# A change to a kernel

A Trainium2 kernel in raw Bass for eight cores. Each change is traced through the code before it is run; then its result is given, and at the end why.

## The inputs

From the reference program:

~~~python
D_MODEL = 1024
BATCH = 8
SEQ = 2048
DEPTH = 2
DEC_BATCH = 128
DEC_SEQ = 8
PAST_LEN = 16384
PAGE_SIZE = 128
MIX_WIDTH = D_MODEL
POOL_WIDTH = MIX_WIDTH // 2
CONV_WIDTH = MIX_WIDTH - POOL_WIDTH
POOL_WINDOWS = (2, 4, 8, 16)
N_POOL_GROUPS = len(POOL_WINDOWS)
POOL_GC = POOL_WIDTH // N_POOL_GROUPS
POOL_BUF = max(POOL_WINDOWS) - 1
CONV_K = 3
CONV_BUF = CONV_K - 1
N_CONV_HEADS = 8
D_FF = 4 * D_MODEL
PLE_DIM = 256
IN_COLS = POOL_WIDTH + 3 * CONV_WIDTH
EPS = 1e-6
kernel_name = "hybrid_pool_shortconv_decoder_step"
def setup_inputs(seed: int = 0) -> dict:
    key = jax.random.key(seed)
    ks = jax.random.split(key, 24)
    n = lambda k, s, sc=1.0: jax.random.normal(k, s, jnp.float32) * sc
    return {
        "x_prompt": n(ks[0], (BATCH, SEQ, D_MODEL)),
        "x_sample": n(ks[1], (DEC_BATCH, DEC_SEQ, D_MODEL)),
        "state_pool": n(ks[2], (DEPTH, DEC_BATCH, POOL_BUF, POOL_WIDTH)),
        "state_conv": n(ks[3], (DEPTH, DEC_BATCH, CONV_BUF, CONV_WIDTH)),
        "p_prompt": n(ks[4], (DEPTH, BATCH, SEQ, PLE_DIM)),
        "p_sample": n(ks[5], (DEPTH, DEC_BATCH, DEC_SEQ, PLE_DIM)),
        "norm_mix": 1.0 + n(ks[6], (DEPTH, D_MODEL), 0.05),
        "w_in": n(ks[7], (DEPTH, D_MODEL, IN_COLS), D_MODEL ** -0.5),
        "pool_w": n(ks[8], (DEPTH, N_POOL_GROUPS, POOL_GC, POOL_GC), POOL_GC ** -0.5),
        "pool_scale": 1.0 + n(ks[9], (DEPTH, POOL_WIDTH), 0.1),
        "conv_w": n(ks[10], (DEPTH, CONV_K, CONV_WIDTH), CONV_K ** -0.5),
        "conv_b": n(ks[11], (DEPTH, CONV_WIDTH), 0.02),
        "w_out": n(ks[12], (DEPTH, MIX_WIDTH, D_MODEL), MIX_WIDTH ** -0.5),
        "norm_mlp": 1.0 + n(ks[13], (DEPTH, D_MODEL), 0.05),
        "w_up": n(ks[14], (DEPTH, D_MODEL, D_FF), D_MODEL ** -0.5),
        "w_down": n(ks[15], (DEPTH, D_FF, D_MODEL), D_FF ** -0.5),
        "norm_ple": 1.0 + n(ks[16], (DEPTH, D_MODEL), 0.05),
        "w_ple_gate": n(ks[17], (DEPTH, D_MODEL, D_MODEL), D_MODEL ** -0.5),
        "w_ple_proj": n(ks[18], (DEPTH, PLE_DIM, D_MODEL), PLE_DIM ** -0.5),
        "norm_f": 1.0 + n(ks[19], (D_MODEL,), 0.05),
    }
~~~

## The kernel

This version passes the check below. Parts that the changes do not touch are left out, as marked.

~~~python
import numpy as np
from contextlib import ExitStack
import concourse.bass as bass
import concourse.mybir as mybir
from concourse.bass_utils import run_bass_kernel_spmd
F32 = mybir.dt.float32
BF16 = mybir.dt.bfloat16
AF = mybir.ActivationFunctionType
ALU = mybir.AluOpType
NCORES = 8
D = 1024
KT = 8
SEQ = 2048
NS = 128
NSEQ = 16
DSEQ = 8
DEPTH = 2
DFF = 4096
PLE = 256
EPS = 1e-6
POOL_BUF = 15
CONV_BUF = 2
HE = POOL_BUF + 1
ER = POOL_BUF + DSEQ
CR = CONV_BUF + DSEQ
TW = [512, 512, 512, 512, 128]
TOFF = [0, 512, 1024, 1536, 2048]
NTOK = SEQ + NS
NT = 5
SMP = 4
NSLOT = 9
V_NMIX, V_NMLP, V_NPLE, V_NF, V_PSC, V_CW, V_CB = 0, 16, 32, 48, 56, 64, 88
NVEC = 96
PARTS = ("u", "c", "v", "b")
def in_groups(l):
    return [[0, SMP], [1], [2], [3]] if l == 0 else [[0], [1, SMP], [2], [3]]
def in_halves(l):
    return [1] if l == 0 else [0, 1]
def by_tile():
    return [(c, t) for grp in ([0, SMP], [1], [2], [3]) for c in range(KT) for t in grp]
def by_column():
    return [(c, t) for c in range(KT) for t in range(NT)]
def up_order(q):
    if q:
        return by_column()
    return [(c, t) for wave in ([0, SMP, 1], [2], [3]) for c in range(4) for t in wave] + \
           [(c, t) for c in range(4, KT) for t in range(NT)]
def down_order(q):
    return by_tile() if q == 3 else by_column()
def gate_order(l):
    alone = lambda t: [(c, t) for c in range(KT)]
    if l == DEPTH - 1:
        return [u for t in range(NT) for u in alone(t)]
    woven = []
    for c in range(4):
        woven += [(c, 1), (2 * c, SMP), (2 * c + 1, SMP)]
    return alone(0) + woven + alone(1)[4:] + alone(2) + alone(3)
def arrival():
    order = []
    for k in range(KT):
        order += [(0, k), (1, k)]
        if k >= 2:
            order += [(2, i) for i in (range(3) if k == 2 else [k])]
    return order + [(3, k) for k in range(KT)]
def on_pool(c, t):
    return t != SMP and c % 2 == 0
def weight_blocks():
    out = []
    for l in range(DEPTH):
        for half in range(2):
            out += [("in", l, part * 2 + half) for part in (0, 2, 3, 1)]
        out += [("out", l, i) for i in range(4)]
        for q in range(4):
            out += [("up", l, q * 4 + i) for i in range(4)] + [("down", l, q * 4 + i) for i in range(4)]
        out += [("ple", l, 0)] + [("gate", l, i) for i in range(4)]
    return out
BLOCKS = weight_blocks()
BLOCK_NO = {b: i for i, b in enumerate(BLOCKS)}
def block_of(key):
    kind, l = key[0], key[1]
    if kind == "in":
        part, g = key[2], key[3]
        return ("in", l, {"u": 0, "b": 1, "c": 2, "v": 3}[part] * 2 + g // 2)
    if kind in ("up", "down"):
        return (kind, l, key[2] * 4 + key[3] // 2)
    if kind == "ple":
        return ("ple", l, 0)
    return (kind, l, key[2] // 2)
def gathers(nm):
    return nm[2] != SMP and nm[:2] != ("mix", 0) and nm != ("fin", DEPTH - 1, 3)
def reduced(nm):
    return nm[2] == SMP and nm[0] != "fin" and nm[:2] != ("mix", 0)
class Plan:
    def __init__(self):
        self.now, self.later, self.n = 0.0, [], 0
        self.bank, self.prior, self.held = {}, {}, set()
        self.next_bank, self.occupant = 0, [None] * 8
        self.steps = {}
        self.at = None
        self.slot, self.loads, self.slot_user, self.free = {}, {}, [None] * NSLOT, [True] * NSLOT
        self.before_load = {}
        self.issued, self.limit = 4, 4
        self.sums, self.rooted, self.waiting = {}, {}, {}
        self.lay_out()
    def take_bank(self, key, hold=False):
        while self.next_bank in self.held:
            self.next_bank = (self.next_bank + 1) % 8
        b = self.next_bank
        self.next_bank = (b + 1) % 8
        self.bank[key], self.prior[key], self.occupant[b] = b, self.occupant[b], key
        if hold:
            self.held.add(b)
        if key[0] in ("in", "out", "up", "down", "gate", "ple"):
            self.slot_user[self.slot[block_of(key)]] = key
        return b
    def more(self, limit=None):
        if limit is not None:
            self.limit = limit
        while self.issued < min(self.limit, len(BLOCKS)) and any(self.free):
            s = self.free.index(True)
            blk = BLOCKS[self.issued]
            self.slot[blk], self.free[s] = s, False
            self.before_load[blk] = self.slot_user[s]
            self.loads.setdefault(self.at, []).append(blk)
            self.issued += 1
    def done_with(self, *blks):
        for blk in blks:
            self.free[self.slot[blk]] = True
            self.more()
    def put(self, *step):
        self.steps.setdefault(self.at, []).append(step)
    def after(self, ahead, fn):
        self.n += 1
        self.later.append((self.now + ahead, self.n, fn))
    def advance(self, by):
        to = self.now + by
        while self.later:
            it = min(self.later, key=lambda z: z[:2])
            if it[0] > to:
                break
            self.later.remove(it)
            self.now = it[0]
            it[2]()
        self.now = to
    def drain(self):
        while self.later:
            it = min(self.later, key=lambda z: z[:2])
            self.later.remove(it)
            self.now = max(self.now, it[0])
            it[2]()
    def unit(self, key, t, n=KT):
        self.at = key
        self.advance(n * (TW[t] / 2400.0 + 0.0025))
    def follow(self, nm, k, wait, lag, pace, gap=1.5, then=None, head=None, slow=0.0):
        t = nm[2]
        gathered = gathers(nm)
        def square():
            self.put("sq", nm, k)
            if reduced(nm):
                if k == KT - 1:
                    self.after(0.3, reduce)
            elif gathered:
                self.after(0.3, add)
            else:
                self.after(lag, lambda: stat(k))
        def add():
            self.put("add", nm, k)
            if k == KT - 1:
                self.after(8.7 + slow, lambda: stat(None))
        def reduce():
            self.put("sum", nm)
            self.after(lag - 0.3, lambda: stat(None))
        def applies(ahead):
            def one(i):
                self.put("apply", nm, i)
                if i == KT - 1:
                    b = self.bank[("stat", nm)]
                    self.after(9.0, lambda: self.held.discard(b))
                    if then:
                        self.put("store", t)
            for i in range(KT):
                self.after(ahead + i * pace, lambda i=i: one(i))
        def stat(k):
            if ("stat", nm) not in self.bank:
                self.take_bank(("stat", nm), hold=True)
            self.put("stat", nm, k)
            self.sums[nm] = self.sums.get(nm, 0) + 1
            if self.sums[nm] < (1 if gathered or reduced(nm) else KT):
                return
            if head:
                assert head not in self.rooted
                self.waiting.setdefault(head, []).append((nm, applies))
                return
            others = self.waiting.get(nm, [])
            self.rooted[nm] = [nm] + [o for o, _ in others]
            self.put("root", nm)
            applies(gap)
            for _, other in others:
                other(gap + KT * pace)
        self.after(wait, square)
    def lay_out(self):
        for i in range(4):
# ... lines 203 to 218 left out
        self.at = "end"
# ... lines 220 to 223 left out
        def tell(p, g, t):
            self.unit(("in", 0, p, g, t), t)
        def root_bank(t):
            take(("stat", ("mix", 0, t)), hold=True)
        def applied(t):
            b = self.bank[("stat", ("mix", 0, t))]
            self.after(9.0, lambda: self.held.discard(b))
# ... lines 231 to 284 left out
        self.at = ("in", 0, "b", 1, 3)
# ... lines 286 to 302 left out
    def folds(self, l):
        def one(i):
            for gp in range(2):
                self.take_bank(("fold", l, i, gp))
                self.put("fold", l, i, gp)
        for i in range(4):
            self.after(2.0 + 2.5 * i, lambda i=i: one(i))
    def res_stage(self, kind, l, q, order, norm, pace3):
        for c, t in order:
            key = (kind, l, c, t) if q is None else (kind, l, q, c, t)
            self.take_bank(key)
            self.follow((norm, l, t), c, 0.0, 5.0, pace3 if t == 3 else 1.0)
            self.unit(key, t)
            if t == 3 and c % 2:
                self.done_with(block_of(key))
    def up_stage(self, l, q):
        for c, t in up_order(q):
            key = ("up", l, q, c, t)
            self.take_bank(key)
            self.unit(key, t)
            if q == 0 and (c, t) == (3, 3):
                self.done_with(("up", l, 0), ("up", l, 1))
            elif t == SMP and c % 2 and (q or c > 3):
                self.done_with(block_of(key))
    def gate_stage(self, l):
        last = l == DEPTH - 1
        for c, t in gate_order(l):
            nm = ("fin", l, t) if last else ("mix", l + 1, t)
            self.take_bank(("gate", l, c, t))
            self.take_bank(("ple", l, c, t))
            if last:
                self.follow(nm, c, 3.0, 4.5, 0.9 if t in (3, SMP) else 2.0, then="store")
            else:
                pace = 0.9 if t == SMP else 2.4 if t == 3 else 2.0
                self.follow(nm, c, 3.0, 4.5, pace, gap=10.0 if t == 3 else 1.5, head=("mix", l + 1, 1) if t == SMP else None,
                            slow=3.0 if t == 3 else 0.0)
            self.unit(("gate", l, c, t), t, 10)
            if c % 2 and t == (SMP if last else 3):
                self.done_with(("gate", l, c // 2))
                if c == KT - 1:
                    self.done_with(("ple", l, 0))
PLAN = Plan()
def norm_column(nm):
    return {"mix": V_NMIX + nm[1] * 8, "mlp": V_NMLP + nm[1] * 8, "ple": V_NPLE + nm[1] * 8, "fin": V_NF}[nm[0]]
class Signal:
    def __init__(self, nc, es, name, known, by=1):
        self.sem, self.name, self.by, self.n = es.enter_context(nc.semaphore(name)), name, by, 0
        self.known, self.seen = None if known is None else known[name], {}
    def up(self, key=None):
        self.n += self.by
        self.seen[key] = self.n
        return self.by
    def at(self, key):
        return 1 if self.known is None else self.known[key]
def program(known):
    nc = bass.Bass("TRN2", target_bir_lowering=False)
    dt_in = lambda name, shape: nc.dram_tensor(name, shape, F32, kind="ExternalInput").ap()
    dt_out = lambda name, shape: nc.dram_tensor(name, shape, F32, kind="ExternalOutput").ap()
# ... lines 361 to 380 left out
    bank, steps, loads = plan.bank, plan.steps, plan.loads
    es = ExitStack()
    with es:
        sb = lambda name, shape, dt: es.enter_context(nc.sbuf_tensor(name, shape, dt))
# ... lines 385 to 393 left out
        EH = sb("EH", [128, 4, NSEQ * POOL_BUF], F32)
        CVH = sb("CVH", [128, DEPTH, 4, NSEQ * CONV_BUF], F32)
# ... lines 396 to 406 left out
        ps = [es.enter_context(nc.psum_tensor(f"ps{i}", [128, 512], F32)) for i in range(8)]
        af = lambda off, n: arena[:, off:off + n]
        E_T = [pE[:, i * 528:(i + 1) * 528] for i in range(4)]
        T_T = [af(0, 528), af(528, 528)]
        CV_T = [af(1056, 516), af(1572, 516)]
        Z_T = af(2088, 512)
        R_T = [af(0, 512), af(512, 512), af(1024, 512), af(1536, 512)]
        G_T = [af(0, 512), af(512, 512)]
        TMP_T = [af(1024, 512), af(1536, 512)]
        yt = [fm_all[:, i * 8192:(i + 1) * 8192].bitcast(F32).rearrange("p (k n) -> p k n", k=KT) for i in range(2)]
        stage = fm_all[:, KT * TOFF[3] + 6 * 512:KT * TOFF[3] + 8 * 512].bitcast(F32)
        first_sq = [sqf[:, i, :].bitcast(BF16)[:, j * 512:j * 512 + 512] for j in range(2) for i in range(3)]
        first_sq += [fm[t][:, k, :] for t in (2, 3) for k in (2, 3)]
        made = []
        def signal(name, by=1):
            made.append(Signal(nc, es, name, known, by))
            return made[-1]
        full = signal("full")
        sq, root, cE, cCV, zf, relu, sig, fold = [signal(n) for n in ("sq", "root", "cE", "cCV", "zf", "relu", "sig", "fold")]
        sqv, xnd, cvp, win, tap, hres, fsq, prod, pws, summed = [signal(n) for n in ("sqv", "xnd", "cvp", "win", "tap", "hres", "fsq", "prod", "pws", "summed")]
        const, add, eh_in, eh_out, kE, kS, kCV, cvh, hpool = [signal(n) for n in ("const", "add", "eh_in", "eh_out", "kE", "kS", "kCV", "cvh", "hpool")]
        slot_in = [signal(f"slot{i}", 16) for i in range(NSLOT)]
        late_in = [signal(f"late{i}", 16) for i in range(4)]
        x_in = [[signal(f"x{t}_{i}", 16) for i in range(n)] for t, n in enumerate((4, 4, 2, 2, 1))]
        vec_in, cvh_in, eh_load, pw_in, p_load = [signal(n, 16) for n in ("vec_in", "cvh_in", "eh_load", "pw_in", "p_load")]
        st_npp, st_ncp, st_nps, st_ncs = [signal(n, 16) for n in ("st_npp", "st_ncp", "st_nps", "st_ncs")]
        st_y = [signal(f"st_y{i}", 16) for i in range(4)]
        vcol = lambda c: vec[:, c:c + 1]
        def wcol(blk, cc, k):
            o = (cc * KT + k) * 128 if blk[0] == "in" else k * 256 + cc * 128
            return ring[:, plan.slot[blk], o:o + 128]
        def x_part(t, k):
            return x_in[t][k * len(x_in[t]) // KT]
        def norm_input(nm, k):
            name, l, t = nm
            if name == "mlp":
                return hres, ("out", l, k, t)
            if name == "ple":
                return hres, ("down", l, 3, k, t)
            lg = l if name == "fin" else l - 1
            return (hpool, (lg, k, t)) if on_pool(k, t) else (hres, ("gate", lg, k, t))
# ... lines 448 to 470 left out
        def square_place(nm, k):
            odd = gathered.index(nm) % 2
            if k == 0:
                return 2 if odd else 0
            return ((1, 0) if odd else (1, 2))[(k - 1) % 2]
        def square_freed(nm, k):
            if k >= 3:
                return nm, k - 2
            i = gathered.index(nm)
            return (gathered[i - 1], 6 if k == 0 else 7) if i else None
# ... lines 481 to 508 left out
            def bank_free(key):
                prior = plan.prior[key]
                if prior is not None and prior[0] != "warm":
                    s, at = read_by(prior)
                    e.wait_ge(s.sem, s.at(at))
            def weights_in(key, cc):
                blk = block_of(key)
                s = slot_in[plan.slot[blk]]
                e.wait_ge(s.sem, s.at(blk))
                if cc and BLOCK_NO[blk] < 4:
                    e.wait_ge(late_in[BLOCK_NO[blk]].sem, late_in[BLOCK_NO[blk]].at(blk))
            def product(key, cc, act, t, ready=None, n=KT):
                b, tw, blk = bank[key], TW[t], block_of(key)
                bank_free(key)
                for k in range(n):
                    if ready:
                        ready(k)
                    mm = e.matmul(ps[b][:, 0:tw], lhsT=wcol(blk, cc, k), rhs=act[t][:, k, :], start=k == 0, stop=k == n - 1)
                mm.then_inc(full.sem, full.up(key))
            def normed(nm):
                def ready(k):
                    e.wait_ge(xnd.sem, xnd.at((nm, k)))
                return ready
            def warm(i, n):
                key = ("warm", i)
                bank_free(key)
                for _ in range(n):
                    mm = e.matmul(ps[bank[key]][:, 0:128], lhsT=ones[:], rhs=ones[:], start=True, stop=True)
                mm.then_inc(full.sem, full.up(key))
            def sum_squares(nm, q, first, last, k=None):
                b, tw = bank[("stat", nm)], TW[nm[2]]
                mm = e.matmul(ps[b][:, 0:tw], lhsT=ones[:], rhs=q[:, 0:tw], start=first, stop=last)
                mm.then_inc(full.sem, full.up(("stat", nm, k)))
            def behind(key):
                for step in steps.get(key, ()):
                    if step[0] == "stat":
                        nm, k = step[1], step[2]
                        if k is None:
                            bank_free(("stat", nm))
                            if reduced(nm):
                                e.wait_ge(summed.sem, summed.at(nm))
                                sum_squares(nm, ssum, True, True)
                                continue
                            e.wait_ge(add.sem, add.at((nm, KT - 1)))
                            sum_squares(nm, sqa[:, gathered.index(nm) % 2, :], True, True)
                        else:
                            if k == 0:
                                bank_free(("stat", nm))
                            e.wait_ge(sq.sem, sq.at((nm, k)))
                            sum_squares(nm, sqs[:, k, :] if nm[2] == SMP else first_sq[k % 6], k == 0, k == KT - 1, None if k == KT - 1 else k)
                    elif step[0] == "fold":
                        _, l, i, gp = step
                        blk = ("out", l, i)
                        s = slot_in[plan.slot[blk]]
                        bank_free(step)
                        if gp == 0:
                            e.wait_ge(s.sem, s.at(blk))
                            e.wait_ge(pws.sem, pws.at(l))
                        for gg in range(2):
                            g = 2 * gp + gg
                            mm = e.matmul(ps[bank[step]][:, gg * 256:gg * 256 + 256], lhsT=pwb[:, g, :],
                                          rhs=ring[:, plan.slot[blk], g * 256:g * 256 + 256], start=True, stop=True)
                        mm.then_inc(full.sem, full.up(step))
            def in_unit(l, p, g, t, ready=None):
                key = ("in", l, p, g, t)
                if t == in_groups(l)[0][0]:
                    weights_in(key, g % 2)
                product(key, g % 2, xn, t, ready)
                behind(key)
# ... lines 578 to 591 left out
            def lead(t, order):
                for i, k in order:
                    key = ("in", 0, PARTS[i], 0, t)
                    if k == 0:
                        bank_free(key)
                        if t == 0:
                            weights_in(key, 0)
                    if i == 0:
                        e.wait_ge(xnd.sem, xnd.at((("mix", 0, t), k)))
                    mm = e.matmul(ps[bank[key]][:, 0:512], lhsT=wcol(block_of(key), 0, k), rhs=xn[t][:, k, :], start=k == 0, stop=k == KT - 1)
                    if k == KT - 1:
                        mm.then_inc(full.sem, full.up(key))
# ... lines 604 to 639 left out
                        e.wait_ge(fold.sem, fold.at(("fold", l, c // 2, 1)))
                    def mixed(k, t=t, c=c):
                        if c == 0:
                            if k < 4:
                                e.wait_ge(win.sem, win.at((l, k, t)))
                            else:
                                e.wait_ge(tap.sem, tap.at(("y", l, k - 4, t)))
# ... lines 647 to 659 left out
                        def squared(k, t=t, c=c):
                            if c == 0:
                                e.wait_ge(fsq.sem, fsq.at(("up", l, q, k, t)))
# ... lines 663 to 679 left out
        def scalar_program(e):
            def take_root(nms):
                for nm in nms:
                    b, tw = bank[("stat", nm)], TW[nm[2]]
                    e.wait_ge(full.sem, full.at(("stat", nm, KT - 1 if nm[:2] == ("mix", 0) else None)))
                    e.activation(out=ps[b][:, 0:tw], in_=ps[b][:, 0:tw], func=AF.Ln, scale=1.0 / D, bias=EPS).then_inc(root.sem, root.up(("ln", nm)))
                for nm in nms:
                    b, tw = bank[("stat", nm)], TW[nm[2]]
                    e.wait_ge(root.sem, root.at(("ln", nm)))
                    e.activation(out=ps[b][:, 0:tw], in_=ps[b][:, 0:tw], func=AF.Exp, scale=-0.5).then_inc(root.sem, root.up(nm))
            def behind(key):
                for step in steps.get(key, ()):
                    if step[0] == "sq":
                        nm, k = step[1], step[2]
                        t = nm[2]
                        s, at = norm_input(nm, k)
                        e.wait_ge(s.sem, s.at(at))
                        if t == SMP:
                            e.activation(out=sqs[:, k, :], in_=h[t][:, k, :], func=AF.Square).then_inc(sq.sem, sq.up((nm, k)))
                            continue
                        if not gathers(nm):
                            if k == 0:
                                e.wait_ge(add.sem, add.at((gathered[-1], KT - 1)))
                            if k >= 6:
                                e.wait_ge(full.sem, full.at(("stat", nm, k - 6)))
                            e.activation(out=first_sq[k % 6], in_=h[t][:, k, :], func=AF.Square).then_inc(sq.sem, sq.up((nm, k)))
                            continue
                        freed = square_freed(nm, k)
                        if freed:
                            e.wait_ge(add.sem, add.at(freed))
                        e.activation(out=sqf[:, square_place(nm, k), :], in_=h[t][:, k, :], func=AF.Square).then_inc(sq.sem, sq.up((nm, k)))
                    elif step[0] == "root":
                        take_root(plan.rooted[step[1]])
                    elif step[0] == "fold":
                        _, l, i, gp = step
                        e.wait_ge(full.sem, full.at(step))
                        e.activation(out=ring[:, plan.slot[("out", l, i)], gp * 512:gp * 512 + 512], in_=ps[bank[step]][:], func=AF.Copy).then_inc(fold.sem, fold.up(step))
            def first_squares(nm, ks):
                t = nm[2]
                for k in ks:
                    e.wait_ge(x_part(t, k).sem, 16)
                    if t == SMP:
                        e.activation(out=sqs[:, k, :], in_=h[t][:, k, :], func=AF.Square).then_inc(sq.sem, sq.up((nm, k)))
                        continue
                    n = 8 * t + k
                    if n >= 10:
                        m = n - 10
                        e.wait_ge(full.sem, full.at(("stat", ("mix", 0, m // 8), m % 8)))
                    e.activation(out=first_sq[n % 10], in_=h[t][:, k, :], func=AF.Square).then_inc(sq.sem, sq.up((nm, k)))
            def copy_u(x):
                l, g, t = x
# ... lines 731 to 733 left out
                if was:
                    e.wait_ge(win.sem, win.at(was))
                    if was[2] == SMP:
                        e.wait_ge(eh_out.sem, eh_out.at(was))
                    else:
                        e.wait_ge(kE.sem, kE.at(was))
                if t == SMP:
                    e.activation(out=e_tok(E_of(x))[:, :, POOL_BUF:ER], in_=rows(ps[b][:, 0:tw]), func=AF.Copy).then_inc(cE.sem, cE.up(x))
                else:
                    e.activation(out=E_of(x)[:, HE:HE + tw], in_=ps[b][:, 0:tw], func=AF.Copy).then_inc(cE.sem, cE.up(x))
            def copy_c(x):
                l, g, t = x
# ... lines 746 to 748 left out
                if was:
                    e.wait_ge(tap.sem, tap.at(("y",) + was))
                    e.wait_ge(kCV.sem, kCV.at(was))
                    e.wait_ge(zf.sem, zf.at(was))
                if x == (1, 0, 0):
                    e.wait_ge(prod.sem, prod.at((0, 7, 3)))
                    e.wait_ge(hpool.sem, hpool.at((0, 6, 3)))
                if t == SMP:
                    e.activation(out=cv_tok(CV_of(x))[:, :, CONV_BUF:CR], in_=rows(ps[b][:, 0:tw]), func=AF.Copy).then_inc(cCV.sem, cCV.up(x))
                else:
                    e.activation(out=CV_of(x)[:, CONV_BUF:CONV_BUF + tw], in_=ps[b][:, 0:tw], func=AF.Copy).then_inc(cCV.sem, cCV.up(x))
            def first_tap(x):
                l, g, t = x
# ... lines 762 to 807 left out
            for l in range(DEPTH):
# ... lines 809 to 822 left out
                for q in range(4):
                    for c, t in up_order(q):
# ... lines 825 to 827 left out
                        if q == 0 and i % (4 * 40) == 0:
                            e.wait_ge(tap.sem, tap.at(("y",) + last_in(l)))
                            e.wait_ge(kCV.sem, kCV.at(last_in(l)))
                        if i >= 4:
                            e.wait_ge(fsq.sem, fsq.at(up_keys[i - 4]))
                        e.activation(out=R_T[i % 4][:, 0:tw], in_=ps[b][:, 0:tw], func=AF.Relu).then_inc(relu.sem, relu.up(key))
                        behind(key)
                    for c, t in down_order(q):
                        behind(("down", l, q, c, t))
                for c, t in gate_order(l):
# ... lines 838 to 842 left out
                    if (c, t) == (0, 0):
                        e.wait_ge(fsq.sem, fsq.at(("up", l, 3, 7, SMP)))
                    e.activation(out=G_T[i % 2][:, 0:tw], in_=ps[b][:, 0:tw], func=AF.Sigmoid).then_inc(sig.sem, sig.up(key))
                    behind(key)
            behind("end")
        def vector_program(e):
            def apply(nm, k):
                name, l, t = nm
                b, tw = bank[("stat", nm)], TW[t]
                if k == 0:
                    e.wait_ge(root.sem, root.at(nm))
                if name == "fin":
                    if t >= 2 and k % 4 == 0:
                        s = st_y[2 * (t % 2) + k // 4]
                        e.wait_ge(s.sem, s.at(t - 2))
                    dst = yt[t % 2][:, k, 0:tw]
                else:
                    dst = xn[t][:, k, :]
                e.scalar_tensor_tensor(out=dst, in0=h[t][:, k, :], scalar=vcol(norm_column(nm) + k), in1=ps[b][:, 0:tw],
                                       op0=ALU.mult, op1=ALU.mult).then_inc(xnd.sem, xnd.up((nm, k)))
            def behind(key):
                for step in steps.get(key, ()):
                    if step[0] == "apply":
                        apply(step[1], step[2])
                    elif step[0] == "sum":
                        nm = step[1]
                        e.wait_ge(sq.sem, sq.at((nm, KT - 2)))
                        e.tensor_reduce(out=ssum7, in_=sqs[:, 0:KT - 1, :].rearrange("p k n -> p n k"), axis=mybir.AxisListType.X, op=ALU.add).then_inc(summed.sem, summed.up())
                        e.wait_ge(sq.sem, sq.at((nm, KT - 1)))
                        e.wait_ge(summed.sem, summed.n)
                        e.tensor_tensor(out=ssum[:], in0=ssum7, in1=sqs[:, KT - 1, :], op=ALU.add).then_inc(summed.sem, summed.up(nm))
            def product_cv(x):
                l, g, t = x
                b, tw = bank[("in", l, "v", g, t)], TW[t]
                e.wait_ge(cCV.sem, cCV.at(x))
                e.wait_ge(full.sem, full.at(("in", l, "v", g, t)))
                if t == SMP:
                    c3 = cv_tok(CV_of(x))[:, :, CONV_BUF:CR]
                    e.tensor_tensor(out=c3, in0=c3, in1=rows(ps[b][:, 0:tw]), op=ALU.mult).then_inc(cvp.sem, cvp.up(x))
                else:
                    c2 = CV_of(x)[:, CONV_BUF:CONV_BUF + tw]
                    e.tensor_tensor(out=c2, in0=c2, in1=ps[b][:, 0:tw], op=ALU.mult).then_inc(cvp.sem, cvp.up(x))
            def windows(x):
                l, g, t = x
                tw, w = TW[t], 2 << g
                E = E_of(x)
                e.wait_ge(cE.sem, cE.at(x))
                e.wait_ge(eh_in.sem, eh_in.at(x))
                if t == SMP:
                    tok = lambda T: e_tok(T)[:, :, POOL_BUF:ER]
# ... lines 893 to 903 left out
                if t == SMP or g == 1:
                    if t == SMP and g >= 2:
                        s = (l, g, 0 if l == 0 else 1)
                        e.wait_ge(kS.sem, kS.at(s))
                    for i in range(g + 1):
                        sh, v = 1 << i, (2 << i) - 1
                        T = T_T[i % 2]
# ... lines 911 to 946 left out
            def scale_pool_w(l, src):
                e.wait_ge(pw_in.sem, pw_in.at(l))
                for g in range(4):
                    e.tensor_scalar(out=pwb[:, g, :], in0=src[:, g * 128:(g + 1) * 128], scalar1=vcol(V_PSC + l * 4 + g), scalar2=0.5 if g == 0 else 1.0,
                                    op0=ALU.mult, op1=ALU.mult).then_inc(pws.sem, pws.up(l))
            def applies(nm):
                for k in range(KT):
                    apply(nm, k)
# ... lines 955 to 984 left out
            for l in range(DEPTH):
# ... lines 986 to 997 left out
                def residual(key, c, t):
                    e.wait_ge(full.sem, full.at(key))
                    e.tensor_tensor(out=h[t][:, c, :], in0=h[t][:, c, :], in1=ps[bank[key]][:, 0:TW[t]], op=ALU.add).then_inc(hres.sem, hres.up(key))
                    behind(key)
                for c, t in by_tile():
                    residual(("out", l, c, t), c, t)
                for q in range(4):
                    for c, t in up_order(q):
                        key = ("up", l, q, c, t)
                        R = R_T[up_turns[key] % 4][:, 0:TW[t]]
# ... lines 1008 to 1014 left out
                for c, t in gate_order(l):
                    key = ("gate", l, c, t)
                    tw, b2 = TW[t], bank[("ple", l, c, t)]
                    G = G_T[g_turns[key] % 2][:, 0:tw]
                    e.wait_ge(sig.sem, sig.at(key))
                    e.wait_ge(full.sem, full.at(("ple", l, c, t)))
                    if on_pool(c, t):
                        i = p_turns[key]
                        if i >= 2:
                            e.wait_ge(hpool.sem, hpool.at(p_keys[i - 2][1:]))
                        e.tensor_tensor(out=TMP_T[i % 2][:, 0:tw], in0=G, in1=ps[b2][:, 0:tw], op=ALU.mult).then_inc(prod.sem, prod.up((l, c, t)))
                    else:
                        e.tensor_tensor(out=ps[b2][:, 0:tw], in0=G, in1=ps[b2][:, 0:tw], op=ALU.mult).then_inc(prod.sem, prod.up((l, c, t)))
                        e.wait_ge(prod.sem, prod.n)
                        e.tensor_tensor(out=h[t][:, c, :], in0=h[t][:, c, :], in1=ps[b2][:, 0:tw], op=ALU.add).then_inc(hres.sem, hres.up(key))
                    behind(key)
            behind("end")
        def gpsimd_program(e):
            def load(blk):
                kind, l, i = blk
                s = plan.slot[blk]
                user = plan.before_load[blk]
                if user:
                    e.wait_ge(full.sem, full.at(user))
                if kind == "in":
                    dst, src = ring[:, s, :].rearrange("p (c n) -> p c n", c=2), w_in[l, i].rearrange("c p n -> p c n")
                else:
                    w = w_ple[l] if kind == "ple" else {"out": w_out, "up": w_up, "down": w_down, "gate": w_gate}[kind][l, i]
                    dst, src = ring[:, s, :], w.rearrange("p a b -> p (a b)")
                e.dma_start(out=dst, in_=src).then_inc(slot_in[s].sem, slot_in[s].up(blk))
            def behind(key):
                for step in steps.get(key, ()):
                    if step[0] == "add" and step[2]:
                        nm, k = step[1], step[2]
                        n = gathered.index(nm)
                        acc = sqf[:, square_place(nm, 0), :]
                        e.wait_ge(sq.sem, sq.at((nm, k)))
                        if k > 1:
                            e.wait_ge(add.sem, add.at((nm, k - 1)))
                        out = acc
                        if k == KT - 1:
                            out = sqa[:, n % 2, :]
                            if n >= 2:
                                e.wait_ge(full.sem, full.at(("stat", gathered[n - 2], None)))
                        e.tensor_tensor(out=out, in0=acc, in1=sqf[:, square_place(nm, k), :], op=ALU.add).then_inc(add.sem, add.up((nm, k)))
                for blk in loads.get(key, ()):
                    load(blk)
            def head_u(x):
                l, g, t = x
                was = u_before(x)
                if was:
                    e.wait_ge(win.sem, win.at(was))
                if l == 1 and u_at[x] - u_at[(1, 0, 0)] < 4:
                    e.wait_ge(full.sem, full.at(("ple", 0, 7, 3)))
                if t == SMP:
                    if g == 0:
                        e.wait_ge(eh_load.sem, eh_load.at(l))
                    e.tensor_copy(out=e_tok(E_of(x))[:, :, 0:POOL_BUF], in_=EH[:, g, :].rearrange("p (s r) -> p s r", r=POOL_BUF)).then_inc(eh_in.sem, eh_in.up(x))
                elif t == 0:
                    e.memset(E_of(x)[:, 0:HE], 0.0).then_inc(eh_in.sem, eh_in.up(x))
                else:
                    e.wait_ge(kE.sem, kE.at((l, g, t - 1)))
                    e.tensor_copy(out=E_of(x)[:, 0:HE], in_=carryE[:, g, :]).then_inc(eh_in.sem, eh_in.up(x))
            def tail_u(x):
                l, g, t = x
                e.wait_ge(cE.sem, cE.at(x))
                e.wait_ge(eh_in.sem, eh_in.at(x))
                if t == SMP:
                    e.tensor_copy(out=EH[:, g, :].rearrange("p (s r) -> p s r", r=POOL_BUF), in_=e_tok(E_of(x))[:, :, DSEQ:ER]).then_inc(eh_out.sem, eh_out.up(x))
                    return
                if t == 0 and l == 1:
                    e.wait_ge(st_npp.sem, st_npp.at(0))
                e.tensor_copy(out=carryE[:, g, :], in_=E_of(x)[:, TW[t]:TW[t] + HE]).then_inc(kE.sem, kE.up(x))
            def head_cv(x):
                l, g, t = x
# ... lines 1090 to 1092 left out
                if x == (1, 0, 0):
                    e.wait_ge(prod.sem, prod.at((0, 7, 3)))
                    e.wait_ge(hpool.sem, hpool.at((0, 6, 3)))
                if t == SMP:
                    if (l, g) == (0, 0):
                        e.wait_ge(cvh_in.sem, 16)
                    e.tensor_copy(out=cv_tok(CV_of(x))[:, :, 0:CONV_BUF], in_=CVH[:, l, g, :].rearrange("p (s r) -> p s r", r=CONV_BUF)).then_inc(cvh.sem, cvh.up(x))
                elif t == 0:
                    e.memset(CV_of(x)[:, 0:CONV_BUF], 0.0).then_inc(cvh.sem, cvh.up(x))
                else:
                    e.wait_ge(kCV.sem, kCV.at((l, g, t - 1)))
                    e.tensor_copy(out=CV_of(x)[:, 0:CONV_BUF], in_=carryCV[:, g, :]).then_inc(cvh.sem, cvh.up(x))
            def tail_cv(x):
                l, g, t = x
                e.wait_ge(cvp.sem, cvp.at(x))
                e.wait_ge(cvh.sem, cvh.at(x))
                if t == SMP:
                    e.tensor_copy(out=CVH[:, l, g, :].rearrange("p (s r) -> p s r", r=CONV_BUF), in_=cv_tok(CV_of(x))[:, :, DSEQ:CR]).then_inc(kCV.sem, kCV.up(x))
                    return
                if t == 0 and l == 1:
                    e.wait_ge(st_ncp.sem, st_ncp.at(0))
                e.tensor_copy(out=carryCV[:, g, :], in_=CV_of(x)[:, TW[t]:TW[t] + CONV_BUF]).then_inc(kCV.sem, kCV.up(x))
            def keep_sum(x):
                l, g, t = x
                if g >= 2 and t < 3:
                    e.wait_ge(win.sem, win.at(("scan",) + x))
                    if t:
                        e.wait_ge(kS.sem, kS.at((l, g, t - 1)))
                    e.tensor_copy(out=carryS[:, g:g + 1], in_=T_T[g % 2][:, HE + TW[t] - 1:HE + TW[t]]).then_inc(kS.sem, kS.up(x))
            def u_side(x):
                head_u(x)
                tail_u(x)
            def cv_side(x):
                head_cv(x)
                tail_cv(x)
# ... lines 1128 to 1145 left out
            for l in range(DEPTH):
# ... lines 1147 to 1162 left out
                for x in u_turns:
                    if x[0] == l and x[1] == 3:
                        e.wait_ge(win.sem, win.at(x))
                e.wait_ge(cE.sem, cE.at(last_in(l)))
                e.dma_start(out=pT, in_=p_in[l]).then_inc(p_load.sem, p_load.up(l))
                for q in range(4):
# ... lines 1169 to 1172 left out
                for c, t in gate_order(l):
                    key = ("gate", l, c, t)
                    if on_pool(c, t):
                        e.wait_ge(prod.sem, prod.at((l, c, t)))
                        e.tensor_tensor(out=h[t][:, c, :], in0=h[t][:, c, :], in1=TMP_T[p_turns[key] % 2][:, 0:TW[t]], op=ALU.add).then_inc(hpool.sem, hpool.up((l, c, t)))
                    behind(key)
            behind("end")
        def sync_program(e):
            def load_x(t):
                src = x_s if t == SMP else x_p[t]
                n = KT // len(x_in[t])
                for i, s in enumerate(x_in[t]):
                    e.dma_start(out=h[t][:, i * n:i * n + n, :], in_=src[:, i * n:i * n + n, :]).then_inc(s.sem, s.up(0))
            def store_y(t):
                i = t % 2
                dst = y_s if t == SMP else y_p[t]
                for hf in range(2):
                    s = st_y[2 * i + hf]
                    e.wait_ge(xnd.sem, xnd.at((("fin", DEPTH - 1, t), 4 * hf + 3)))
                    e.dma_start(out=dst[:, hf * 4:hf * 4 + 4, :], in_=yt[i][:, hf * 4:hf * 4 + 4, 0:TW[t]]).then_inc(s.sem, s.up(t))
            def behind(key):
                for step in steps.get(key, ()):
                    if step[0] == "store":
                        store_y(step[1])
            e.dma_start(out=vec[:], in_=vecs).then_inc(vec_in.sem, vec_in.up(0))
            load_x(0)
            e.wait_ge(slot_in[3].sem, 16)
            load_x(SMP)
            load_x(1)
            e.dma_start(out=EH[:], in_=sp_in[0]).then_inc(eh_load.sem, eh_load.up(0))
            e.dma_start(out=CVH[:], in_=sc_in).then_inc(cvh_in.sem, cvh_in.up(0))
            load_x(2)
            load_x(3)
            e.dma_start(out=stage, in_=pool_w[0].rearrange("p a b -> p (a b)")).then_inc(pw_in.sem, pw_in.up(0))
            for l in range(DEPTH):
                for g in range(4):
                    e.wait_ge(kE.sem, kE.at((l, g, 3)))
                e.dma_start(out=npp[l], in_=carryE[:, :, 1:POOL_BUF + 1]).then_inc(st_npp.sem, st_npp.up(l))
                e.wait_ge(kCV.sem, kCV.at((l, 3, 3)))
                e.dma_start(out=ncp[l], in_=carryCV[:]).then_inc(st_ncp.sem, st_ncp.up(l))
                e.wait_ge(eh_out.sem, eh_out.at((l, 3, SMP)))
                e.dma_start(out=nps[l], in_=EH[:]).then_inc(st_nps.sem, st_nps.up(l))
                e.dma_start(out=ncs[l], in_=CVH[:, l]).then_inc(st_ncs.sem, st_ncs.up(l))
                if l + 1 < DEPTH:
                    e.wait_ge(st_nps.sem, st_nps.at(l))
                    e.dma_start(out=EH[:], in_=sp_in[l + 1]).then_inc(eh_load.sem, eh_load.up(l + 1))
                    e.wait_ge(tap.sem, tap.at(("y",) + last_in(l)))
                    e.dma_start(out=Z_T, in_=pool_w[l + 1].rearrange("p a b -> p (a b)")).then_inc(pw_in.sem, pw_in.up(l + 1))
            for c, t in gate_order(DEPTH - 1):
                behind(("gate", DEPTH - 1, c, t))
# ... lines 1223 to 1227 left out
        def _(e):
            tensor_program(e)
        @block.scalar
        def _(e):
            scalar_program(e)
        @block.vector
        def _(e):
            vector_program(e)
        @block.gpsimd
        def _(e):
            gpsimd_program(e)
        @block.sync
        def _(e):
            sync_program(e)
    return nc, {s.name: s.seen for s in made}
def build():
    _, counts = program(None)
    return program(counts)[0]
_NC = None
def kernel(x_prompt, x_sample, state_pool, state_conv, p_prompt, p_sample,
# ... lines 1248 to 1251 left out
    if _NC is None:
        _NC = build()
# ... lines 1254 to 1258 left out
    def blocks(w):
        w = f(w)
        l, kk, n = w.shape
        w = w.reshape(l, kk // 1024, KT, 128, n // 256, 256)
        return f(w.transpose(0, 1, 4, 3, 2, 5).reshape(l, kk // 1024 * (n // 256), 128, KT, 256))
    shared = dict(vecs=f(vecs.T), w_in=f(blocks(w_in).reshape(DEPTH, 8, 128, KT, 2, 128).transpose(0, 1, 4, 2, 3, 5).reshape(DEPTH, 8, 2, 128, KT * 128)), w_out=blocks(w_out), w_up=blocks(w_up), w_down=blocks(w_down),
                  w_gate=blocks(w_ple_gate), pool_w=f(f(pool_w).transpose(0, 3, 1, 2)),
                  w_ple=f(f(w_ple_proj).reshape(DEPTH, 2, 128, D).transpose(0, 2, 1, 3)))
# ... lines 1267 to 1281 left out
    R = res.results
# ... lines 1283 to 1292 left out
~~~

## The check

Each version is built for the chip and then run in the instruction-level simulator with its race detector on. The run must end, and the outputs must be finite and agree with the reference within bounds. A version can fail by a data race, a semaphore race, a deadlock, NaN or inf, wrong values, a read of memory that it has not written, or a refusal by the build. The simulator fills memory that was never written with NaN and refuses most reads of bytes that still belong to an earlier tile.

## Change 1, to the kernel above

~~~diff
--- before.py
+++ after.py
@@ -64,6 +64,10 @@
     return order + [(3, k) for k in range(KT)]
 def on_pool(c, t):
     return t != SMP and c % 2 == 0
+def shared(nm):
+    return nm[0] == "fin" and nm[2] in (2, 3)
+def applied_on_pool(nm, k):
+    return shared(nm) and k in ((1, 3, 5) if nm[2] == 2 else (1, 4, 6))
 def weight_blocks():
     out = []
     for l in range(DEPTH):
@@ -173,6 +177,8 @@
         def applies(ahead):
             def one(i):
                 self.put("apply", nm, i)
+                if applied_on_pool(nm, i):
+                    self.after(2.5, lambda: self.put("scale", nm, i))
                 if i == KT - 1:
                     b = self.bank[("stat", nm)]
                     self.after(9.0, lambda: self.held.discard(b))
@@ -331,7 +337,7 @@
             self.take_bank(("gate", l, c, t))
             self.take_bank(("ple", l, c, t))
             if last:
-                self.follow(nm, c, 3.0, 4.5, 0.9 if t in (3, SMP) else 2.0, then="store")
+                self.follow(nm, c, 3.0, 4.5, {2: 1.4, 3: 0.6, SMP: 0.9}.get(t, 2.0), then="store")
             else:
                 pace = 0.9 if t == SMP else 2.4 if t == 3 else 2.0
                 self.follow(nm, c, 3.0, 4.5, pace, gap=10.0 if t == 3 else 1.5, head=("mix", l + 1, 1) if t == SMP else None,
@@ -422,9 +428,9 @@
             made.append(Signal(nc, es, name, known, by))
             return made[-1]
         full = signal("full")
-        sq, root, cE, cCV, zf, relu, sig, fold = [signal(n) for n in ("sq", "root", "cE", "cCV", "zf", "relu", "sig", "fold")]
+        sq, root, cE, cCV, zf, relu, sig, fold, scaled = [signal(n) for n in ("sq", "root", "cE", "cCV", "zf", "relu", "sig", "fold", "scaled")]
         sqv, xnd, cvp, win, tap, hres, fsq, prod, pws, summed = [signal(n) for n in ("sqv", "xnd", "cvp", "win", "tap", "hres", "fsq", "prod", "pws", "summed")]
-        const, add, eh_in, eh_out, kE, kS, kCV, cvh, hpool = [signal(n) for n in ("const", "add", "eh_in", "eh_out", "kE", "kS", "kCV", "cvh", "hpool")]
+        const, add, eh_in, eh_out, kE, kS, kCV, cvh, hpool, rooted = [signal(n) for n in ("const", "add", "eh_in", "eh_out", "kE", "kS", "kCV", "cvh", "hpool", "rooted")]
         slot_in = [signal(f"slot{i}", 16) for i in range(NSLOT)]
         late_in = [signal(f"late{i}", 16) for i in range(4)]
         x_in = [[signal(f"x{t}_{i}", 16) for i in range(n)] for t, n in enumerate((4, 4, 2, 2, 1))]
@@ -432,6 +438,7 @@
         st_npp, st_ncp, st_nps, st_ncs = [signal(n, 16) for n in ("st_npp", "st_ncp", "st_nps", "st_ncs")]
         st_y = [signal(f"st_y{i}", 16) for i in range(4)]
         vcol = lambda c: vec[:, c:c + 1]
+        root_copy = {2: Z_T, 3: EH[:].rearrange("p a b -> p (a b)")[:, 0:512]}
         def wcol(blk, cc, k):
             o = (cc * KT + k) * 128 if blk[0] == "in" else k * 256 + cc * 128
             return ring[:, plan.slot[blk], o:o + 128]
@@ -687,6 +694,11 @@
                     b, tw = bank[("stat", nm)], TW[nm[2]]
                     e.wait_ge(root.sem, root.at(("ln", nm)))
                     e.activation(out=ps[b][:, 0:tw], in_=ps[b][:, 0:tw], func=AF.Exp, scale=-0.5).then_inc(root.sem, root.up(nm))
+                    if shared(nm):
+                        if nm[2] == 3:
+                            e.wait_ge(st_nps.sem, st_nps.at(DEPTH - 1))
+                        e.wait_ge(root.sem, root.at(nm))
+                        e.activation(out=root_copy[nm[2]], in_=ps[b][:, 0:tw], func=AF.Copy).then_inc(root.sem, root.up(("copy", nm)))
             def behind(key):
                 for step in steps.get(key, ()):
                     if step[0] == "sq":
@@ -710,6 +722,11 @@
                         e.activation(out=sqf[:, square_place(nm, k), :], in_=h[t][:, k, :], func=AF.Square).then_inc(sq.sem, sq.up((nm, k)))
                     elif step[0] == "root":
                         take_root(plan.rooted[step[1]])
+                    elif step[0] == "scale":
+                        nm, k = step[1], step[2]
+                        y = yt[nm[2] % 2][:, k, :]
+                        e.wait_ge(rooted.sem, rooted.at((nm, k)))
+                        e.activation(out=y, in_=y, func=AF.Identity, scale=vcol(norm_column(nm) + k)).then_inc(scaled.sem, scaled.up((nm, k)))
                     elif step[0] == "fold":
                         _, l, i, gp = step
                         e.wait_ge(full.sem, full.at(step))
@@ -852,7 +869,9 @@
                 if k == 0:
                     e.wait_ge(root.sem, root.at(nm))
                 if name == "fin":
-                    if t >= 2 and k % 4 == 0:
+                    if shared(nm) and k == KT - 1:
+                        e.wait_ge(root.sem, root.at(("copy", nm)))
+                    if t >= 2 and (k % 4 == 0 or k == 5):
                         s = st_y[2 * (t % 2) + k // 4]
                         e.wait_ge(s.sem, s.at(t - 2))
                     dst = yt[t % 2][:, k, 0:tw]
@@ -862,7 +881,7 @@
                                        op0=ALU.mult, op1=ALU.mult).then_inc(xnd.sem, xnd.up((nm, k)))
             def behind(key):
                 for step in steps.get(key, ()):
-                    if step[0] == "apply":
+                    if step[0] == "apply" and not applied_on_pool(step[1], step[2]):
                         apply(step[1], step[2])
                     elif step[0] == "sum":
                         nm = step[1]
@@ -1057,6 +1076,13 @@
                             if n >= 2:
                                 e.wait_ge(full.sem, full.at(("stat", gathered[n - 2], None)))
                         e.tensor_tensor(out=out, in0=acc, in1=sqf[:, square_place(nm, k), :], op=ALU.add).then_inc(add.sem, add.up((nm, k)))
+                    elif step[0] == "apply" and applied_on_pool(step[1], step[2]):
+                        nm, k = step[1], step[2]
+                        t = nm[2]
+                        s = st_y[2 * (t % 2) + k // 4]
+                        e.wait_ge(root.sem, root.at(("copy", nm)))
+                        e.wait_ge(s.sem, s.at(t - 2))
+                        e.tensor_tensor(out=yt[t % 2][:, k, :], in0=h[t][:, k, :], in1=root_copy[t], op=ALU.mult).then_inc(rooted.sem, rooted.up((nm, k)))
                 for blk in loads.get(key, ()):
                     load(blk)
             def head_u(x):
@@ -1184,12 +1210,17 @@
                 for i, s in enumerate(x_in[t]):
                     e.dma_start(out=h[t][:, i * n:i * n + n, :], in_=src[:, i * n:i * n + n, :]).then_inc(s.sem, s.up(0))
             def store_y(t):
-                i = t % 2
+                i, nm = t % 2, ("fin", DEPTH - 1, t)
+                n = 2 if shared(nm) else 4
                 dst = y_s if t == SMP else y_p[t]
-                for hf in range(2):
-                    s = st_y[2 * i + hf]
-                    e.wait_ge(xnd.sem, xnd.at((("fin", DEPTH - 1, t), 4 * hf + 3)))
-                    e.dma_start(out=dst[:, hf * 4:hf * 4 + 4, :], in_=yt[i][:, hf * 4:hf * 4 + 4, 0:TW[t]]).then_inc(s.sem, s.up(t))
+                for lo in range(0, KT, n):
+                    s = st_y[2 * i + lo // 4]
+                    for k in range(lo, lo + n):
+                        if applied_on_pool(nm, k):
+                            e.wait_ge(scaled.sem, scaled.at((nm, k)))
+                        else:
+                            e.wait_ge(xnd.sem, xnd.at((nm, k)))
+                    e.dma_start(out=dst[:, lo:lo + n, :], in_=yt[i][:, lo:lo + n, 0:TW[t]]).then_inc(s.sem, s.up(t))
             def behind(key):
                 for step in steps.get(key, ()):
                     if step[0] == "store":
~~~

### Trace

1. The diff, hunk by hunk.
   - `shared` selects `fin` tiles 2 and 3. `applied_on_pool` selects k = 1, 3, 5 (tile 2) and 1, 4, 6 (tile 3).
   - `applies` adds a `scale` step 2.5 after each such apply, and the `fin` paces change to 1.4 and 0.6.
   - Two new semaphores, `scaled` and `rooted`. `root_copy` maps tile 2 to `Z_T` and tile 3 to the first 512 columns of `EH`.
   - `take_root` adds a ScalarE Copy from `ps[b]` to `root_copy`, keyed `("copy", nm)`. The ScalarE `behind` gains an in-place Identity with `scale=vcol(...)` on `yt`.
   - The VectorE `apply` gains a copy wait at k = 7 and a store wait at k = 5. Its `behind` skips the Pool columns.
   - The Pool `behind` gains the multiply into `yt`. `store_y` stores in pairs for shared tiles.

2. Names. `shared` and `applied_on_pool` are defined at module level before `PLAN = Plan()`. `kernel` has a local `shared = dict(...)`, but only that function's scope sees it. `rooted` in `program` is a local Signal, while the plan's table is read as `plan.rooted[...]`. Semaphores come to about 69. In `one(i)` the lambda captures `i` as a function argument, so each scale step keeps its own k.

3. Which engine applies each column?
   - Tile 2: VectorE does 0, 2, 4, 6, 7 and Pool does 1, 3, 5. Tile 3: VectorE does 0, 2, 3, 5, 7 and Pool does 1, 4, 6. Together these are all eight columns.
   - Every other nm fails `shared`, so VectorE keeps it. The Pool test `step[0] == "add" and step[2]` is false for an apply, so the `elif` is reached.

4. Are the new operands legal? Pool reads `h`, `Z_T` or `EH` and writes `yt`, all SBUF, so the ban on GpSimd touching PSUM is respected; that is the reason for the copy. `EH` is [128, 4, 240], 960 fp32 when flattened, so 0:512 fits. `Z_T` is 512 wide, as are both tiles. Identity takes a [128, 1] per-partition scale, which the Trainium skill allows in its account of the affine step.

5. Does the copy into `Z_T` overwrite something live? Columns 2088 to 2600 do not meet `R_T` (0 to 2048), `G_T` or `TMP_T`. In layer 1, ScalarE waits at its first up unit on `tap.at(("y",) + last_in(l))`, after the last tap has finished. The earlier `pool_w` load into `Z_T` belongs to layer 0's end. `rest_of_conv` and `first_tap` are left out and are not guessed at; the printed wait closes the taps.

6. Does the copy into `EH` overwrite bytes still being stored? Before it stands `e.wait_ge(st_nps.sem, st_nps.at(DEPTH - 1))`, value 32. Sync issues the second `nps` store after waiting `eh_out.at((1, 3, SMP))`. Layer 0's `nps` store is also waited, before `EH` is reloaded, so 32 means both have landed. Pool's own accesses to `EH` precede that `eh_out`. No printed line reads the old contents afterwards.

7. Can Pool write `yt` while an older store reads it?
   - Tile 2, k = 1 and 3: `st_y[0].at(0)` = 16; k = 5: `st_y[1].at(0)` = 16. Tile 3, k = 1: `st_y[2]`; k = 4 and 6: `st_y[3]`, again 16 from tile 1.
   - VectorE waits at k = 0 and at 4 (tile 2) or 5 (tile 3). Without the added k == 5 clause tile 3's second half would be unguarded on VectorE; the clause covers it.
   - `yt` overlays `fm`. PE's down reads precede the `fin` statistic on PE, whose matmuls complete in program order, and Pool waits for a root derived from it.

8. Do two stores on one semaphore break a count?
   - For tile 2, lo = 0 and 2 add 32 to `st_y[0]`: 16, then 48. `seen[2]` keeps the last value, 48. The sample tile waits for 48, the full sum, so no partial count of either DMA satisfies it. Nobody waits for 32.
   - Can tile 2's increments meet a wait for 16? Its lo = 0 store needs column 0, whose VectorE write already waited for 16. The same holds in the other half through column 4, or column 5 for tile 3. Tile 3's pair ends at 48 likewise.

9. Is each stored column complete? For lo = 0 of tile 2, sync waits xnd of column 0 and scaled of column 1. Tile 3's lo = 4 waits scaled of 4 and xnd of 5; lo = 6 waits scaled of 6 and xnd of 7. The scale reads `yt` after `rooted.at((nm, k))`, an increment on the finished Pool multiply. The arithmetic is (h·root)·w in place of (h·w)·root, a rounding difference only.

10. Does Pool read finished `h`? The copy follows the statistic, the statistic follows all eight squares, and each square waited on `hres` or `hpool` of its column. That covers columns written by either engine.

11. Is there a cycle?
    - ScalarE's scale at a key waits on Pool's apply at the same or an earlier key. Pool needs `prod` up to there, VectorE needs `sig` up to there, and ScalarE issues `sig` before `behind(key)`.
    - Tile 3's scale for k = 6 lies 1.9 after its store step (6·0.6 + 2.5 against 7·0.6). Sync then merely waits; the sample tile's VectorE writes need store 2, which sync issued before store 3. Tile 2's last scale (9.5) precedes its k = 7 (9.8).
    - `lay_out` at its end is left out, but `behind("end")` is printed for ScalarE, VectorE and Pool.

12. When is the statistic bank given back? `read_by` is left out. Column 7 stays on VectorE, whose wait on `root.at(("copy", nm))` makes `xnd` of column 7 imply that the ScalarE copy has also read the bank. Pool never reads it.

13. Can the copy and the VectorE reads meet in one bank? On `root`, VectorE's column 0 waits only for `root.at(nm)`, the Exp. The copy waits for that same value, so both engines can read `ps[b]` at once, unordered until column 7. The Trainium skill's PSUM page counts a ScalarE read against a VectorE read in one bank and quadrant as a collision on the chip. As memory accesses, neither side changes a byte, so the ordinary notion of a race, with at least one write, is not met. Whether the detector counts two reads is not shown by any printed line. This stays open as the one real risk.

14. Weighing. Buffer reuse, store counts, column cover, progress and operand legality all close on printed lines. The riskiest new access is the ScalarE copy reading the root's bank beside VectorE; the k = 7 wait closes any later rewriting of the bank, but not the overlap of the two reads. If a failure comes, it should be a bank conflict there. With two reads not counted as a race, the forecast is that the version passes.

Verdict before the run: it passes the check (chance of passing: 69 in 100).

### Result

The version failed with a data race.

~~~text
PsumBankConflict: PSUM bank conflict (core 0): DVE READ(ps3) and the earlier Activation READ(ps3) both use PSUM bank 3, partitions 0-31, and nothing orders them: the earlier instruction is Activation instruction #883 and engine DVE is only synchronized with Activation instructions through #882.
Prior Instruction I-12740 : ACT Activation out=[dt.float32@EH_set:[[960, 128], [1, 512]]] in=[dt.float32@ps3_set:[[512, 128], [1, 512]], 0, 1, 0] func=ActivationFunctionType.Copy  update:S[root]++1
Current Instruction I-15606 : DVE TensorScalarPtr out=[dt.float32@fm_set+4096:[[8704, 128], [1, 512]]] in=[dt.float32@h3_set:[[4096, 128], [1, 512]], dt.float32@vec_set+48:[[96, 128], [1, 1]], dt.float32@ps3_set:[[512, 128], [1, 512]]] op0=AluOpType.mult reverse0=False op1=AluOpType.mult reverse1=False apply_transpose=False is_tensor_scalar_addr=False is_scalar_tensor_tensor=True is_tensor_tensor_scan=False negate_second_output=False  update:S[xnd]++1
~~~

## Trying a fix

Step 13 found this. Activation #883 is tile 3's `("copy", nm)` from ps3 into `EH`; DVE's column 0 (`vec_set+48`, `h3`) waits `root.at(nm)`, reaching only the Exp, #882. The copy wait must move from k = 7 to k = 0, for both shared tiles.

~~~diff
--- before.py
+++ after.py
@@ -868,8 +868,6 @@
                 b, tw = bank[("stat", nm)], TW[t]
                 if k == 0:
-                    e.wait_ge(root.sem, root.at(nm))
+                    e.wait_ge(root.sem, root.at(("copy", nm) if shared(nm) else nm))
                 if name == "fin":
-                    if shared(nm) and k == KT - 1:
-                        e.wait_ge(root.sem, root.at(("copy", nm)))
                     if t >= 2 and (k % 4 == 0 or k == 5):
                         s = st_y[2 * (t % 2) + k // 4]
~~~

All VectorE reads of both shared banks now follow the ScalarE copy, whose count also implies the Exp; column 7 keeps that order for bank reuse. No count changes. The copy depends on no VectorE apply: tile 3's extra wait is for an `nps` store issued earlier, so no cycle appears. What remains is a fault hidden behind this one, in the stores or in left-out final waits; the printed counts give none, so passing is likely. Chance of passing: 88 in 100.

The patched version passed the check.

The run confirms that ordering VectorE's reads of the bank behind the copy is accepted, with no second fault showing; the patched version was not run on a chip. The patch cures the fault and gives up only the overlap of the copy with the first columns. The cause's "must move" for "both shared tiles" is too strong: by the plan tile 2 was already ordered by a `sig` wait, so only tile 3 needed it. The try's "The copy depends on no VectorE apply" holds only of the same tile's applies: ScalarE reaches tile 3's copy after tile 2's scale steps, and these wait through Pool for the stores of columns that VectorE applied for tile 0. Those applies come earlier, so there is still no cycle.

## Why change 1 failed

The rule is the Trainium skill's on its PSUM page: colliding reads, ScalarE with VectorE included, raise `PSUM_COLLISION` and mostly return wrong data, so a chip would be harmed if these reads overlap. Before the change, the in-place Exp was ScalarE's last access to the root's bank, and its count, awaited at column 0, released VectorE.

The trace in hindsight. Step 13 found the exact pair and left it open as a risk, but discounted it: "neither side changes a byte, so the ordinary notion of a race, with at least one write, is not met". That set a general definition above a statement already at hand: the PSUM page it cited includes reads against reads. Step 14 then forecast a pass on the assumption that two reads are not counted.

Step 13 also spoke of both tiles as one. Working `follow` through, as step 11 began to do with its 9.5 and 9.8, parts them. Tile 2's root falls 12.0 after unit (7, 2) starts, behind gate (4, 3), and its first apply 1.5 later, behind gate (5, 3). There VectorE has first waited for a `sig` that ScalarE issued after the copy. Tile 3's root and applies land at "end", where no `sig` wait intervenes.

Step 12 is right that the k = 7 wait would guard any later reuse of the bank, but that wait does nothing for tile 3's columns 0, 2, 3 and 5. In the patched version the wait at k = 0 does both jobs.

To carry over. When a change adds a second engine's read of a PSUM bank, look for a wait that orders it against every other engine's access to that bank × quadrant, reads included. Test this at the tail of the schedule too, where waits for later work no longer order the pair.
